# A change to a kernel

A Trainium2 kernel in raw Bass. Each change is traced through the code before it is run; then its result is given, and at the end why.

## The inputs

From the reference program:

~~~python
D_MODEL = 1024
BATCH = 1
SEQ = 512
DEPTH = 2
GRID_W = 64
Q_BLOCK = 128
ROPE_THETA = 10000.0
EPS = 1e-6
GQA_HEADS = 8
GQA_KV_HEADS = 2
GQA_GROUP = GQA_HEADS // GQA_KV_HEADS
GQA_HEAD_DIM = 64
GQA_WIDTH = GQA_HEADS * GQA_HEAD_DIM
GQA_KV_WIDTH = GQA_KV_HEADS * GQA_HEAD_DIM
MLA_HEADS = 8
MLA_Q_RANK = 256
MLA_KV_RANK = 128
MLA_NOPE_DIM = 64
MLA_ROPE_DIM = 32
MLA_V_DIM = 64
MLA_QK_DIM = MLA_NOPE_DIM + MLA_ROPE_DIM
MLA_WIDTH = MLA_HEADS * MLA_V_DIM
MIX_WIDTH = GQA_WIDTH + MLA_WIDTH
IN_SIZES = (GQA_WIDTH, GQA_KV_WIDTH, GQA_KV_WIDTH, MLA_Q_RANK, MLA_KV_RANK + MLA_ROPE_DIM)
IN_WIDTH = sum(IN_SIZES)
IN_OFFSETS = tuple(int(v) for v in np.cumsum(IN_SIZES)[:-1])
MEM_TOKENS = 256
MEM_HEADS = 4
MEM_HEAD_DIM = 128
MEM_WIDTH = MEM_HEADS * MEM_HEAD_DIM
N_EXPERTS = 16
EXPERT_FF = 512
EC_CAPACITY_FACTOR = 2
CTX_LEN = 256
N_GROUPS = 4
GROUP_W = D_MODEL // N_GROUPS
HEAD_DIM = 64
N_HEADS = GROUP_W // HEAD_DIM
NA_WIN_ROWS = 8
NA_WIN_COLS = 16
def setup_inputs(seed=0):
    out = dict(first_inputs(seed))
    for name, value in second_inputs(seed + 1).items():
        if name != "x":
            out[name + "_2"] = value
    return out
def setup_inputs(seed=0):
    import zlib
    import numpy as np
    out = dict(_drawn_inputs(seed))
    spreads = {}
    factors = {'gqa_q_norm': 3.982,
     'gqa_k_norm': 3.686,
     'mla_q_norm': 3.524,
     'out_norm_gqa': 2.927,
     'out_norm_mla': 3.155,
     'ln_mem': 8.0,
     'ln_mem_kv': 8.0,
     'ln_ffn': 3.695,
     'ln_final': 2.809,
     'norm1_g_2': 7.996,
     'norm2_g_2': 4.569,
     'na_rpb_2': 41.251,
     'sgu_ln_g_2': 8.0,
     'sgu_ln_b_2': 8.0,
     'sgu_b_2': 8.0,
     'diff_lq1_2': 8.0,
     'diff_lk1_2': 8.0,
     'diff_lq2_2': 8.0,
     'diff_lk2_2': 8.0,
     'diff_subln_g_2': 64.0,
     'final_g_2': 9.061}
    for name, (base, spread) in spreads.items():
        noise = np.random.default_rng([zlib.crc32(name.encode()), seed]).standard_normal(out[name].shape)
        drawn = base * np.exp(spread * noise) if base else spread * noise
        out[name] = __import__('jax').numpy.asarray(drawn.astype(out[name].dtype))
    for name, factor in factors.items():
        out[name] = (out[name] * factor).astype(out[name].dtype)
    return out
~~~

## The kernel

This version passes the check below. Parts that the changes do not touch are left out, as marked.

~~~python
import math
from contextlib import ExitStack
import numpy as np
import concourse.bass as bass
from concourse import mybir
from concourse.alu_op_type import AluOpType as ALU
F32 = mybir.dt.float32
F32R = mybir.dt.float32r
ACT = mybir.ActivationFunctionType
AX = mybir.AxisListType.X
ADD, MUL, SUB, MAX = ALU.add, ALU.mult, ALU.subtract, ALU.max
P = 128
D = 1024
KD = D // P
T = 512
TB = T // P
CT = 256
L = 2
# ... lines 19 to 161 left out
ENGINES = ("tensor_step", "vector_step", "scalar_step", "pool_step")
# ... lines 163 to 166 left out
        assert key not in self.at, key
        self.at[key] = value
    def after(self, key):
        sem, value = self.known[key] if self.known is not None else ("tensor_step", 1)
        return self.sems[sem], value
class Done:
    def __init__(self, steps, name):
        self.steps, self.name, self.count = steps, name, 0
    def __call__(self, *keys):
        self.count += 1
        for key in keys:
            self.steps.put(key, (self.name, self.count))
        return self.steps.sems[self.name], 1
    def meet(self, name):
        self.steps.put(("meet", name, self.name), (self.name, self.count))
        if self.steps.known is None:
            return []
        others = [self.steps.known["meet", name, o] for o in ENGINES if o != self.name]
        return [(self.steps.sems[o], value) for o, value in others if value > 0]
class Ring:
    def __init__(self, steps, name, slots):
        self.steps, self.name, self.slots, self.n, self.owner, self.former = steps, name, slots, 0, {}, None
    def take(self, key):
        slot = self.n % len(self.slots)
        self.n += 1
        self.former = self.free(self.owner[slot]) if slot in self.owner else None
        self.owner[slot] = key
        self.steps.put(("slot", self.name, key), slot)
        return self.slots[slot]
# ... lines 196 to 203 left out
    def get(self, key):
        known = self.steps.known
        return self.slots[0 if known is None else known[("slot", self.name, key)]]
# ... lines 207 to 209 left out
    def free(self, key):
        return ("free", self.name, key)
def build(nc, A, known):
    ctx = ExitStack()
    with ctx:
        def sem(name):
            return ctx.enter_context(nc.semaphore(name))
        tensor_step, vector_step, scalar_step, pool_step = (sem(n) for n in ENGINES)
        sems = dict(zip(ENGINES, (tensor_step, vector_step, scalar_step, pool_step)))
        st = Steps(known, sems)
        after = st.after
# ... lines 221 to 235 left out
        X = sb("x", KD * T)[:, :].rearrange("p (k t) -> p k t", k=KD)
# ... lines 237 to 278 left out
        PB = Ring(st, "PB", banks[0:6])
        PB.pairs = [p[:, :] for p in pairs[0:3]]
        PO = Ring(st, "PO", banks[6:8])
# ... lines 282 to 285 left out
        def packed(key, name, lead, i, *dims):
            at, n = BLOCKS[name][i]
            src = A[name]
            for z in lead:
                src = src[z]
# ... lines 291 to 375 left out
        WF = lambda key: ("free", "W", key)
# ... lines 377 to 410 left out
        for n, key in enumerate(load_order):
# ... lines 412 to 432 left out
        def common(c, tag, sq=3, sums=1):
            parts = dict(SQ=c.ring("SQ" + tag, sq, T), Y=c.ring("Y" + tag, 2, T), N=c(T), SUMS=c(sums, T))
            return dict(parts, AC=Ring(st, "AC" + tag, [parts["SUMS"][:, i, :] for i in range(sums)]))
        def summed_first(tag):
            if tag in (("mix", 1), ("n1x", 0)):
                return 4
            return KD - 1 if tag[0] in ("mem", "moe", "fin1", "fin2", "n2x", "n2c") or tag in (("n1x", 1), ("n1c", 1)) else 0
# ... lines 440 to 444 left out
        B = {}
# ... lines 446 to 484 left out
        C = c(KD, CT)
        vec2 = c(N2)
        ADA = [c(48, 2) for _ in range(L)]
# ... lines 488 to 566 left out
        def _(eng):
            for i in range(4):
                eng.dma_start(X[:, 2 * i:2 * i + 2, :], A["x"].rearrange("(k p) t -> p k t", p=P)[:, 2 * i:2 * i + 2, :]).then_inc(small["xin", i], 16)
            for key, src, dims in chunks:
# ... lines 571 to 573 left out
                eng.dma_start(w[:, 0:int(np.prod(dims))] if len(src.shape) == 2 else as_dims(w, dims), src).then_inc(w_sem[slot_of[key]], 16)
        @block.tensor
        def _(eng):
# ... lines 577 to 588 left out
            def joint3(keys, lhs, rhs, groups, n=T, needs_high=(), needs_low=(), frees=(), parts_of=None):
# ... lines 590 to 594 left out
                end = groups[-1][-1]
# ... lines 596 to 611 left out
            def halves(parts, j, ks=range(KD)):
                return [(parts[0][:, k, P * j:P * j + P], parts[1][:, k, P * j:P * j + P]) for k in ks]
            def tile3(key, lhs, rhs, n=T, free=(), needs=()):
                o = PB.take(key)[:, 0:n]
                if PB.former:
                    eng.wait_ge(*after(PB.former))
                for k, ((ah, al), (bh, bl)) in enumerate(zip(lhs, rhs)):
                    if needs:
                        eng.wait_ge(*after(needs[k]))
                    mm(o, ah, bh, k == 0, False)
                    mm(o, ah, bl, False, False)
                    i = mm(o, al, bh, False, k == len(lhs) - 1)
                i.then_inc(*done(("out", key), *free))
# ... lines 625 to 636 left out
            def norm_sum(tag, S, k, nk, ones, n=T, ring=PO):
                first = summed_first(tag)
                if k < first - 1:
                    return
                if first and k == first - 1:
                    eng.wait_ge(*after(("summed", tag)))
# ... lines 643 to 645 left out
                    mm(ring.get(("ms", tag))[:, 0:n], mat(ones), S["AC"].get(tag)[:, 0:n], True, False).then_inc(*done(S["AC"].free(tag)))
                    return
                eng.wait_ge(*after(("sq", tag, k)))
# ... lines 649 to 654 left out
                i.then_inc(*done(S["SQ"].free((tag, k)), *((("out", ("ms", tag)),) if k == nk - 1 else ())))
            def norm_sums(tag, S, ks, nk, ones, n=T, ring=PO):
                for k in ks:
                    norm_sum(tag, S, k, nk, ones, n, ring)
# ... lines 659 to 679 left out
            def values(us, S, V, blocks, okey, first, last, q):
# ... lines 681 to 693 left out
                i.then_inc(*done(*[turned(S, u).free(u) for u in us], *((("out", okey),) if last else ())))
# ... lines 695 to 708 left out
            def attend_blocks(pus, S, score, V, blocks, okey, nq, between=None, turn_lag=1, value_lag=2, late=False):
                for i in range(len(pus) + value_lag):
# ... lines 711 to 717 left out
                    if value_lag <= i:
                        pu = pus[i - value_lag]
                        us = heads_of(pu)
                        last = pu[3] == nq(pu) - 1
# ... lines 722 to 726 left out
            for l in range(L):
# ... lines 728 to 763 left out
                def gqa_score(pu):
# ... lines 765 to 768 left out
                    high, low = S["H5R"], S["L5R"]
# ... lines 770 to 790 left out
                        tile(("S", u), [S["QM"].get((l, h))[0:QK, q * P:q * P + P]], [S["KM"].get((l, h))[0:QK, :]],
                             free=(S["QM"].free((l, h)), S["KM"].free((l, h))) if q == TB - 1 else ())
# ... lines 793 to 854 left out
                    tile(("S", pu + (0,)), [S["QT"][:, j, q * P:q * P + P]], [S["KT"][:, j, :]], n=CT)
# ... lines 856 to 882 left out
                eng.wait_ge(*after(("summed", ("moe", l))))
                eng.wait_ge(*after(("sq", ("moe", l), KD - 1)))
# ... lines 885 to 891 left out
                i.then_inc(*done(("out", ("msr", l)), S["AC"].free(("moe", l)), S["SQ"].free((("moe", l), KD - 1))))
# ... lines 893 to 973 left out
                def turn_hidden(p):
# ... lines 975 to 980 left out
                    i.then_inc(*done(("out", ("ht", l, p)), S["HH"].free((l, p))))
# ... lines 982 to 1041 left out
            def norm_pairs(n, l, S, ks):
                for k in ks:
                    norm_sum((f"n{n}x", l), S, k, KD, "one1024")
                    if n == 1 or l == 0:
                        norm_sum((f"n{n}c", l), S, k, KD, "one1024", CT)
            for l in range(L):
# ... lines 1048 to 1057 left out
                def project(key, name, js=range(2), ctx_too=True, w=None, then=(), free=None):
                    w = weight_parts((name, l)) if w is None else w
                    then = list(then)
                    for j in js:
                        end = (WF((name, l)),) + ((free,) if free else ()) if j == 1 else ()
                        tile3((key, l, j), halves(w, j), HX, free=() if ctx_too else end)
                        for _ in range(1 + ctx_too):
                            if _:
                                tile3((key, l, j, "c"), halves(w, j), HC, CT, free=end)
# ... lines 1067 to 1070 left out
                def project_rows(key, name, nb, then=()):
                    w = weight_parts((name, l))
                    for c in range(nb):
                        tile3((key, l, c), [(S["HI"][:, k, c * P:c * P + P], S["HT"][:, k, c * P:c * P + P]) for k in range(KD)],
# ... lines 1075 to 1081 stand in the diff
                        for key in [("y2", l, g, j, i) for j in range(2) for i in range(1 + both)]:
                            eng.wait_ge(*after(key))
# ... lines 1084 to 1094 stand in the diff
                        ada(0, 1, k, PO)
                for cols, n, tag, P2 in (("", T, "n1x", HX), ("c", CT, "n1c", HC))[:1 + both]:
                    last = (WF(("w_four", l)),) if both == (cols == "c") else ()
                    joint3([("fa", l, j, "c") if cols else ("fa", l, j) for j in range(2)], [halves(wp, j) for j in range(2)], P2, [range(KD)], n,
                           [("hh", (tag, l), k) for k in range(KD)], [("h2", (tag, l), k) for k in range(KD)], [(), last], ("w_four", l))
# ... lines 1100 to 1113 left out
                if both:
                    norm_sums(("fin1",), S, range(KD), KD, "one1024")
# ... lines 1116 to 1213 left out
                def df_norm(j):
                    norm_sums(("od", l, j), S, range(1), 1, "head64", ring=PB)
                    if both:
                        norm_sums(("odc", l, j), S, range(1), 1, "head64", CT, PB)
# ... lines 1218 to 1225 left out
                for i in range(len(us) + DF_LAG + 1):
# ... lines 1227 to 1239 left out
                    if DF_LAG < i and us[i - DF_LAG - 1][4] == 1:
                        u = us[i - DF_LAG - 1]
                        values([u[:4] + (h,) for h in range(2)], S,
                               lambda u, c: S["V"][:, c + (TB if u[0] == "dc" else 0), 64 * (2 * u[2] + u[4]):64 * (2 * u[2] + u[4]) + 64],
                               6 if u[0] == "d" else 2, df_okey(u), u[3] == 0, df_ends(u), u[3])
# ... lines 1245 to 1252 stand in the diff
                def next_sums(ks):
                    if l:
                        norm_sums(("fin2",), B["fin2"], ks, KD, "one1024")
                    else:
                        norm_pairs(1, 1, B["four", 1], ks)
                for n, (kind, s, i) in enumerate(ff_chunks()):
# ... lines 1259 to 1265 left out
                    if kind == "ff1" and s == 0:
                        XP, CP = [[(S["HH"][:, k, cols], S["HL"][:, k, cols]) for k in range(KD)] for cols in (slice(0, T), slice(T, T + CT))]
                        ms = range(2 * i, 2 * i + 2)
                        if i == 0:
                            first = wh, wl
                            joint3([("f1", l, 0, m) for m in ms], [halves(first, m) for m in ms], XP, [range(KD)], T, [("hh", ("n2x", l), k) for k in range(KD)],
                                   [("h2", ("n2x", l), k) for k in range(KD)], [(), () if both else (WF(key),)])
                            continue
                        for m in ms:
                            tile3(("f1", l, 0, m), halves((wh, wl), m % 2), XP, free=(WF(key),) if m % 2 and not both else ())
                        if both:
                            joint3([("f1c", l, 0, m) for m in range(2)], [halves(first, m) for m in range(2)], CP, [range(KD)], CT, [("hh", ("n2c", l), k) for k in range(KD)],
                                   [("h2", ("n2c", l), k) for k in range(KD)], [(), (WF(("ff1", l, 0, 0)),)])
                            for m in ms:
                                tile3(("f1c", l, 0, m), halves((wh, wl), m % 2), CP, CT, free=(WF(key),) if m % 2 else ())
# ... lines 1281 to 1287 left out
                    else:
                        hid = S["HID"].get((l, s))
                        for m in range(4 * i, 4 * i + 4):
                            c = slice(P * (m % 4), P * (m % 4) + P)
                            for part, cols, N, tag in parts:
                                end = part == parts[-1][0] and m % 4 == 3
# ... lines 1294 to 1302 left out
        def _(eng):
# ... lines 1304 to 1310 left out
            def squares(tag, S, srcs, n=T, needs=None):
                for k, a in enumerate(srcs):
# ... lines 1313 to 1318 left out
                    act(s[:, 0:n], a, ACT.Square).then_inc(*done(("sq", tag, k)))
            def root(tag, S, ring=PO, n=T, bias=None):
                eng.wait_ge(*after(("out", ("ms", tag))))
                y = S["Y"].take(tag)[:, 0:n]
                if S["Y"].former:
                    eng.wait_ge(*after(S["Y"].former))
                act(y, ring.get(("ms", tag))[:, 0:n], ACT.Ln, bias=eps() if bias is None else bias).then_inc(*done())
                eng.wait_ge(scalar_step, done.count)
                act(y, y, ACT.Exp, scale=-0.5).then_inc(*done(("y", tag)))
                eng.wait_ge(scalar_step, done.count)
            def copy(dst, key, src, *keys, ring=PB, **k):
                eng.wait_ge(*after(("out", key)))
                act(dst, src, **k).then_inc(*done(ring.free(key), *keys))
# ... lines 1332 to 1375 left out
            def split_high(key):
# ... lines 1377 to 1379 left out
                act(parts_of(key)[0], raw_of(key)).then_inc(*done(("high", key)))
# ... lines 1381 to 1392 left out
            for l in range(L):
# ... lines 1394 to 1400 left out
                def high(t):
                    eng.wait_ge(*after(("rope", l, t)))
                    act(S["H5R"][:, t, :], S["TA"].get(("g", l, t))).then_inc(*done(("high5", l, t)))
                round_tiles([S["HH"][:, k, :] for k in range(KD)], [H[:, k, :] for k in range(KD)], lambda k: ("h", tag, k), lambda k: ("hh", tag, k))
# ... lines 1405 to 1473 left out
                for k in range(KD):
# ... lines 1475 to 1479 left out
                    act(s, X[:, k, :], ACT.Square).then_inc(*done(("sq", ("mem", l), k)))
# ... lines 1481 to 1488 left out
                        round_tiles([M["HH"][:, k, :] for k in range(KD)], [M["H"][:, k, :] for k in range(KD)], lambda k: ("h", ("mem", l), k), lambda k: ("hh", ("mem", l), k))
# ... lines 1490 to 1505 left out
                for k in range(KD):
                    eng.wait_ge(*after(("x", ("mem", l), k)))
                    act(B["moe", l]["H"][:, k, :], X[:, k, :], ACT.Copy, scale=v1("ln_ffn", l, k)).then_inc(*done(("xg", l, k)))
# ... lines 1509 to 1512 left out
                    act(s, X[:, k, :], ACT.Square).then_inc(*done(("sq", ("moe", l), k)))
# ... lines 1514 to 1577 left out
                if l:
# ... lines 1579 to 1581 left out
                    squares(("n1c", 0), S4, [C[:, k, :] for k in range(KD)], n=CT)
                    eng.wait_ge(*after(("final_scale",)))
                    for k in range(KD):
                        eng.wait_ge(*after(("x", ("moe", l), k)))
                        r, key = (S4["AC"], ("n1x", 0)) if k == 0 else (S4["SQ"], (("n1x", 0), k))
                        s = r.take(key)
                        if r.former:
                            eng.wait_ge(*after(r.former))
# ... lines 1590 to 1609 stand in the diff
                    cols = slice(0, T) if r == 0 else slice(T, T + CT)
                    for k in range(KD):
                        eng.wait_ge(*after(("h", tag, k)))
                        dst = H if parts is None else parts
                        act(dst[:, k, cols], H[:, k, cols], ACT.Identity, bias=ADA[l][:, (0 if n == 1 else 24) + k, r:r + 1]).then_inc(*done(("h2" if parts is None else "hh", tag, k)))
                    if then and r == 0:
                        then()
            def block_high(l, S):
                H, HI = S["H"], S["HI"]
                for r, tag in enumerate((("n1x", l), ("n1c", l))):
                    cols = slice(0, T) if r == 0 else slice(T, T + CT)
                    for k in range(KD):
                        eng.wait_ge(*after(("h", tag, k)))
                        act(HI[:, k, cols], H[:, k, cols], ACT.Identity, bias=ADA[l][:, k, r:r + 1]).then_inc(*done(("hh", tag, k)))
                eng.wait_ge(scalar_step, done.count)
                for k in range(KD):
                    act(H[:, k, cols], H[:, k, cols], ACT.Identity, bias=ADA[l][:, k, 1:2]).then_inc(*done(("hs", tag, k)))
# ... lines 1627 to 1634 left out
            for l in range(L):
# ... lines 1636 to 1685 left out
                def gelu_in(key, n):
# ... lines 1687 to 1695 left out
                    act(s, PB.get(key)[:, 0:n], ACT.Square).then_inc(*done(PB.free(key), ("gs", key)))
# ... lines 1697 to 1723 left out
                def high(dst, key, scale, j, i):
                    cols = (slice(0, T), slice(T, T + CT))[i]
                    eng.wait_ge(*after(("out", key)))
                    act(S[dst][:, j, cols], PB.get(key)[:, 0:(T, CT)[i]], scale=scale).then_inc(*done((key[0] + "h", l, j, i)))
# ... lines 1728 to 1751 left out
                def na_exps(pu):
# ... lines 1753 to 1757 left out
                    for u in heads_of(pu):
                        eng.wait_ge(*after(("nb", u)))
                        p, at = S["PR"].get(u), 2 * pu[3] + u[4]
                        src = p if pu[0] == "n" else PB.get(("Sc", u))[:, 0:CT]
# ... lines 1762 to 1843 left out
                        df_exp(us[i], 1)
                    if DF_LAG < i and df_ends(us[i - DF_LAG - 1]):
                        u = us[i - DF_LAG - 1]
                        shares(df_okey(u), S, u[3] + 1)
# ... lines 1848 to 1854 stand in the diff
                def high(n):
                    kind, s, i = order[n]
                    split_high((kind, l, s, i))
# ... lines 1858 to 1865 stand in the diff
                        ada_rows(1, a // KD - 1, PO)
                    if 0 < n < len(order) - 1:
                        high(n + 1)
                    if kind == "ff2":
                        continue
# ... lines 1871 to 1874 left out
                    for m in range(2 * i, 2 * i + 2):
# ... lines 1876 to 1884 left out
                        act(t[:, 0:N], t[:, 0:N], ACT.Square).then_inc(*done())
# ... lines 1886 to 1888 left out
            squares(("fin2",), S, [X[:, k, :] for k in range(KD)], needs=lambda k: ("x", ("ff", 1), k))
            root(("fin2",), S)
            for k in range(KD):
                eng.wait_ge(*after(("xo", k)))
                eng.dma_start(A["out"][k * P:(k + 1) * P, :], X[:, k, :]).then_inc(sems["out"], 16)
            eng.wait_ge(sems["out"], 16 * KD)
        @block.vector
        def _(eng):
            done = Done(st, "vector_step")
            meet = done.meet
            stt = lambda o, a, s, b, p, q: eng.scalar_tensor_tensor(out=o, in0=a, scalar=s, in1=b, op0=p, op1=q)
# ... lines 1900 to 1908 left out
            ts(final[:, KD:2 * KD], final[:, KD:2 * KD], EPS, None, ADD).then_inc(*done(("final_squares",)))
# ... lines 1910 to 1915 left out
            tt(s[0], s[0], s[1], ADD).then_inc(*done())
# ... lines 1917 to 1919 left out
            def newton(y, m, n, *keys, src_free=(), eps=EPS):
                stt(n, y, -0.5, y, MUL, MUL).then_inc(*done())
                eng.wait_ge(vector_step, done.count)
                stt(n, m, eps, n, ADD, MUL).then_inc(*done(*src_free))
                eng.wait_ge(vector_step, done.count)
                stt(y, n, 1.5, y, ADD, MUL).then_inc(*done(*keys))
# ... lines 1926 to 1931 left out
            def apply(tag, S, src, dst, gains, names, n=T, ring=PO, frees=()):
                y = rstd(tag, S, ring, n)
                for k in range(len(src)):
                    keys = names(k) + ((S["Y"].free(tag),) if k == len(src) - 1 else ()) + (tuple(frees[k]) if frees else ())
                    stt(dst[k], src[k], gains(k), y, MUL, MUL).then_inc(*done(*keys))
# ... lines 1937 to 1942 left out
                    eng.tensor_reduce(s[:, 0:1], PB.get(("S", u))[:, 0:n], AX, MAX, negate=True).then_inc(*done(("nb", u)))
# ... lines 1944 to 1950 left out
                    eng.tensor_copy(pt[:, 0:blocks, :], PB.get_pair(("T", u))[:, 0:blocks * P].rearrange("p (c q) -> p c q", c=blocks)).then_inc(*done(PB.free(("T", u)), ("pt", u, 0)))
# ... lines 1952 to 1982 left out
            def split_low(key):
                eng.wait_ge(*after(("high", key)))
                high, low = parts_of(key)
                tt(low, raw_of(key), high, SUB).then_inc(*done(("split", key)))
# ... lines 1987 to 1990 left out
            def add_x(stage, m, key):
                eng.wait_ge(*after(("out", key)))
                tt(X[:, m, :], X[:, m, :], PB.get(key), ADD).then_inc(*done(PB.free(key), ("x", stage, m)))
            for l in range(L):
# ... lines 1995 to 2012 left out
                def gqa_rope(t):
# ... lines 2014 to 2019 left out
                    tt(a, a, S["TBB"], ADD).then_inc(*done(("rope", l, t), S["QN"].free(("g", l, t))))
# ... lines 2021 to 2037 left out
                def mla_rope(h):
# ... lines 2039 to 2044 left out
                    tt(q[R, :], q[R, :], S["TBB"][R, :], ADD).then_inc(*done(("qmr", l, h)))
# ... lines 2046 to 2052 left out
                def mix_between(i):
# ... lines 2054 to 2059 left out
                    if i == 4:
# ... lines 2061 to 2064 left out
                        tt(K[R, :], K[R, :], S["TBB"][R, :], ADD).then_inc(*done(("ks", l)))
# ... lines 2066 to 2131 left out
                eng.tensor_reduce(SM[:, 1, :], S["EX"], AX, ADD).then_inc(*done())
# ... lines 2133 to 2157 left out
                stt(S["POS"], PB.get(key)[:, 0:TB * EXPERTS].rearrange("p (c e) -> p c e", c=TB), 1.0, S["MK"], ADD, MUL).then_inc(*done(PB.free(key)))
                eng.wait_ge(vector_step, done.count)
                ts(S["POS"], S["POS"], -1.0, None, ADD).then_inc(*done())
# ... lines 2161 to 2169 left out
                def gates(p):
                    key = ("gt", l, p)
                    eng.wait_ge(*after(("out", key)))
                    for hf in range(2):
                        r = slice(CAP * hf, CAP * hf + CAP)
                        eng.tensor_reduce(S["GT"][r, p:p + 1], PB.get(key)[r, 2 * hf:2 * hf + 2], AX, ADD).then_inc(*done(*((PB.free(key), key) if hf else ())))
                    eng.wait_ge(vector_step, done.count)
                def expert_low(p):
                    for ch in range(2):
                        cols, key = slice(512 * ch, 512 * ch + 512), ("y", l, p, ch)
                        eng.wait_ge(*after(("yh", l, p, ch)))
                        stt(S["YL"][:, cols], PB.get(key), S["GT"][:, p:p + 1], S["YH"][:, cols], MUL, SUB).then_inc(*done(PB.free(key), ("yc", l, p, ch)))
                def combine(p):
                    for k in range(KD):
                        key = ("sc", l, p, k)
                        eng.wait_ge(*after(("out", key)))
                        tt(X[:, k, :], X[:, k, :], PB.get(key), ADD).then_inc(*done(PB.free(key), *((("x", ("moe", l), k),) if p == PAIRS - 1 else ())))
                def conditions():
# ... lines 2188 to 2190 left out
                    for i in range(L):
                        lam = v2("lam", i, n=128).rearrange("p (a b) -> p a b", a=4)
                        for z in range(2):
                            tt(AD2[:, 32 * z:32 * z + 32], lam[:, 2 * z, :], lam[:, 2 * z + 1, :], MUL).then_inc(*done())
                            eng.wait_ge(vector_step, done.count)
                            eng.tensor_reduce(LAM[i][:, z:z + 1], AD2[:, 32 * z:32 * z + 32], AX, ADD).then_inc(*done(*((("lamd", i),) if z else ())))
                            eng.wait_ge(vector_step, done.count)
                def conditions_done():
                    flat = lambda a: a.rearrange("p a b -> p (a b)")
                    eng.wait_ge(*after(("ce",)))
                    stt(flat(CS), flat(CE), 1.0, v2("cond", n=16), ADD, MUL).then_inc(*done())
# ... lines 2202 to 2204 left out
                    for i in range(L):
# ... lines 2206 to 2210 left out
                        ts(s[:, 4:5], s[:, 4:5], -lam_init, None, ADD).then_inc(*done())
# ... lines 2212 to 2214 left out
                for p in range(PAIRS):
                    t = S["TH"].get((l, p))
                    eng.wait_ge(*after(("th", l, p)))
                    stt(t, t, 1.0, PB.get(("w_gate", l, p)), ADD, MUL).then_inc(*done(PB.free(("w_gate", l, p))))
# ... lines 2219 to 2221 left out
                    if S["HH"].former:
                        eng.wait_ge(*after(S["HH"].former))
                    stt(h, t, 0.5, PB.get(("w_up", l, p)), MUL, MUL).then_inc(*done(PB.free(("w_up", l, p)), S["TH"].free((l, p)), ("hh", l, p)))
# ... lines 2225 to 2239 left out
            def block_low(l, S):
                for k in range(KD):
                    eng.wait_ge(*after(("hh", ("n1x", l), k)))
                    stt(S["HT"][:, k, 0:T], S["H"][:, k, 0:T], ADA[l][:, k, 0:1], S["HI"][:, k, 0:T], ADD, SUB).then_inc(*done(("h2", ("n1x", l), k)))
            def mod_norm(n, l, S, H, both, parts=None, then=None):
                for r in range(2 if both else 1):
# ... lines 2246 to 2249 left out
                    for k in range(KD):
                        stt(H[:, k, cols], (X, C)[r][:, k, :], (G1, G2)[n - 1][l][:, k, r:r + 1], y, MUL, MUL).then_inc(*done(("h", tag, k), *((S["Y"].free(tag),) if k == KD - 1 else ())))
                    for k in range(KD if n == 2 else 0):
                        eng.wait_ge(*after(("hh", tag, k)))
                        stt(parts["HL"][:, k, cols], H[:, k, cols], ADA[l][:, 24 + k, r:r + 1], parts["HH"][:, k, cols], ADD, SUB).then_inc(*done(("h2", tag, k)))
# ... lines 2255 to 2258 left out
            def ada_columns(l, q, ring):
                key = ("adT", l, q)
                eng.wait_ge(*after(("out", key)))
                src = ring.get(key).rearrange("p (c g r) -> p g c r", c=4, g=4)
                for r in range(2):
                    tt(ADA[l][:, 16 * q:16 * q + 16, r].rearrange("p (g c) -> p g c", g=4), src[:, :, :, r], v2("ada_b", l, 16 * q, n=16).rearrange("p (g c) -> p g c", g=4), ADD).then_inc(*done(*((ring.free(key),) if r else ())))
                    eng.wait_ge(vector_step, done.count)
            def ada_gain(l, n):
                g, at, name = ((G1, 8, "norm1"), (G2, 32, "norm2"))[n - 1]
                for r in range(2):
                    stt(g[l][:, :, r], ADA[l][:, at:at + 8, r], 1.0, v2(name, l, n=8), ADD, MUL).then_inc(*done(*((("adag", l, n),) if r else ())))
                eng.wait_ge(vector_step, done.count)
            for l in range(L):
# ... lines 2272 to 2278 left out
                else:
# ... lines 2280 to 2286 left out
                    for k in range(KD):
                        stt(S["H"][:, k, 0:T], X[:, k, :], final[:, 2 * KD + k:2 * KD + k + 1], y, MUL, MUL).then_inc(*done(("h", tag, k), *((S["Y"].free(tag),) if k == KD - 1 else ())))
                    split_low(("w_four", 0))
                    block_low(0, S)
                    tag = ("n1c", 0)
                    for k in range(KD):
# ... lines 2293 to 2305 stand in the diff
                def branch_low(g, js=range(2)):
                    for j in js:
                        for i in range(1 + both):
                            cols = (slice(0, T), slice(T, T + CT))[i]
                            eng.wait_ge(*after(("yh", l, g, j, i)))
                            tt(S["YL"][:, j, cols], S["YG"][:, j, cols], S["YH"][g][:, j, cols], SUB).then_inc(*done(("y2", l, g, j, i)))
                for i in range(1 + both):
# ... lines 2313 to 2317 left out
                    if both and i == 0:
                        apply(("fin1",), S, [X[:, k, :] for k in range(KD)], [X[:, k, :] for k in range(KD)], lambda k: v1("ln_final", None, k), lambda k: (("x", "fin1", k),))
# ... lines 2320 to 2323 left out
                def gelu_a(key, n):
                    eng.wait_ge(*after(("gs", key)))
                    s, x = S["GS"].get(key)[:, 0:n], S["XH"].get(key)[:, 0:n]
                    ts(s, s, 0.044715, 1.0, MUL, ADD).then_inc(*done())
# ... lines 2328 to 2330 left out
                def gelu_b(key, n, dst):
                    eng.wait_ge(*after(("gh", key)))
                    s, x = S["GS"].get(key)[:, 0:n], S["XH"].get(key)[:, 0:n]
                    stt(dst, s, 1.0, x, ADD, MUL).then_inc(*done(S["GS"].free(key), S["XH"].free(key)))
# ... lines 2335 to 2360 left out
                for c in range(nb):
# ... lines 2362 to 2366 left out
                    tt(v, v, v2("sgu_beta", l, n=256), ADD).then_inc(*done(("vs", l, c)))
# ... lines 2368 to 2370 left out
                def low(dst, high, key, scale, j, i):
# ... lines 2372 to 2374 left out
                    stt(S[dst][:, j, cols], PB.get(key)[:, 0:(T, CT)[i]], scale, S[high][:, j, cols], MUL, SUB).then_inc(*done(PB.free(key), (key[0] + "l", l, j, i)))
# ... lines 2376 to 2381 left out
                for j in range(2):
                    for i in range(1 + both):
# ... lines 2384 to 2388 left out
                        tt(S["TM"][:, 0:n * P].rearrange("p (c q) -> p c q", c=n), PB.get(key)[:, 0:n * P].rearrange("p (c q) -> p c q", c=n), bias, ADD).then_inc(*done(PB.free(key)))
# ... lines 2390 to 2423 left out
                        eng.tensor_tensor_reduce(p[:, 0:T], PB.get(("S", u)), S["BM"].get(u), -1.0, 3.0e38, ADD, ALU.min,
                                                 s[:, 0:1]).then_inc(*done(PB.free(("S", u)), S["BM"].free(u)))
# ... lines 2426 to 2439 left out
                def df_rope(n, j):
# ... lines 2441 to 2446 left out
                    tt(S["Q"][:, j, 0:T] if n == "dq" else a, a, S["TBB"], ADD).then_inc(*done(S["QR"].free((l, n, j)), *keys))
                    eng.wait_ge(vector_step, done.count)
                def df_low(j):
                    high, low, key = S["KH"], S["KL"], ("dk", l, j, "c")
                    eng.wait_ge(*after(("dkh", l, j, 1)))
                    tt(low[:, j, T:T + CT], PB.get(key)[:, 0:CT], high[:, j, T:T + CT], SUB).then_inc(*done(PB.free(key), ("dkl", l, j, 1)))
                    eng.wait_ge(*after(("dkh", l, j, 0)))
                    tt(low[:, j, 0:T], S["TA"].get((l, "dk", j)), high[:, j, 0:T], SUB).then_inc(*done(("dkl", l, j, 0), S["TA"].free((l, "dk", j))))
# ... lines 2455 to 2463 left out
                def df_join(u):
# ... lines 2465 to 2469 left out
                    stt(s[:, 4:5], s[:, 3:4], S["RS"].get(df_okey(u))[:, at:at + 1], LAM[l][:, 4:5], MUL, MUL).then_inc(*done())
                    eng.wait_ge(vector_step, done.count)
                    p, q = S["PR"].get((u, 0))[:, 0:n], S["PR"].get((u, 1))[:, 0:n]
                    stt(p, q, s[:, 4:5], p, MUL, ADD).then_inc(*done(("p", u), S["ST"].free(u), S["PR"].free((u, 1))))
# ... lines 2474 to 2503 left out
                        u = us[i - DF_LAG - 2]
                        c = int(u[0] == "dc")
                        out_scaled(df_okey(u), S, (T, CT)[c], S["YG"][:, u[2], (slice(0, T), slice(T, T + CT))[c]], ("od2", l, u[2], c))
                split_low(("w_out", l, 3))
# ... lines 2508 to 2516 stand in the diff
                    split_low((kind, l, s, i))
                order = list(ff_chunks())
                mod_norm(2, l, S, S["H"], both, S, lambda: low(1))
                for n, (kind, s, i) in enumerate(order):
# ... lines 2521 to 2525 left out
                    if kind == "ff1":
# ... lines 2527 to 2531 left out
                        continue
                    for m in range(4 * i, 4 * i + 4):
                        key = ("f2", l, s, m)
                        eng.wait_ge(*after(("out", key)))
                        stt(X[:, m, :], PB.get(key), ADA[l][:, 40 + m, 0:1], X[:, m, :], MUL, ADD).then_inc(*done(PB.free(key), *((("x", ("ff", l), m),) if s == SLABS - 1 else ())))
                        if both:
                            key = ("f2c", l, s, m)
                            eng.wait_ge(*after(("out", key)))
                            stt(C[:, m, :], PB.get(key)[:, 0:CT], ADA[l][:, 40 + m, 1:2], C[:, m, :], MUL, ADD).then_inc(*done(PB.free(key), *((("c", ("ff", l), m),) if s == SLABS - 1 else ())))
# ... lines 2541 to 2545 left out
            apply(tag, S, [X[:, k, :] for k in range(KD)], [X[:, k, :] for k in range(KD)], lambda k: v2("final", None, k), lambda k: (("xo", k),))
        @block.gpsimd
        def _(eng):
            done = Done(st, "pool_step")
# ... lines 2550 to 2552 left out
            def cosine(key, rkey, S, tab_c, rows=P, ring="QR"):
                eng.wait_ge(*after(key))
                a = S["TA"].take(rkey)[0:rows, :]
                if S["TA"].former:
# ... lines 2557 to 2572 stand in the diff
                    eng.wait_ge(*after(("hs", ("n1c", l), k)))
                    eng.tensor_tensor(S["HT"][:, k, cols], S["H"][:, k, cols], S["HI"][:, k, cols], SUB).then_inc(*done(("h2", ("n1c", l), k)))
            for l in range(L):
                S = B["mix", l]
# ... lines 2577 to 2582 left out
                for h in range(HQ):
# ... lines 2584 to 2586 left out
                    eng.wait_ge(pool_step, done.count)
# ... lines 2588 to 2590 left out
                add_squares(S, [(("mem", l), T)])
                for other in meet(("mem", l)):
                    eng.wait_ge(*other)
                add_squares(B["mem", l], [(("moe", l), T)])
# ... lines 2595 to 2603 left out
                if l:
                    eng.dma_start(vec2, A["vec2"]).then_inc(small[("vec2",)], 16)
                    eng.dma_start(C, A["ctx"].rearrange("(k p) t -> p k t", p=P)).then_inc(small[("ctx",)], 16)
# ... lines 2607 to 2613 left out
            for l in range(L):
# ... lines 2615 to 2639 left out
                def alone_queries(us):
                    eng.wait_ge(pool_step, done.count)
                    for u in us:
# ... lines 2643 to 2645 left out
                        for half in range(2):
# ... lines 2647 to 2653 left out
                            eng.wait_ge(pool_step, done.count)
                            eng.tensor_tensor(alone[r, 1, :], S["Q"][r, j, at:at + P], alone[r, 0, :], SUB).then_inc(*done(("qz", u, half)))
                us = df_units(l)
                for j in range(2):
                    for n in ("dq", "dk"):
                        cosine(("dqr", l, n, j), (l, n, j), S, S["TAB"][:, 0, :])
                    if j == 0:
# ... lines 2661 to 2667 stand in the diff
    return st.at
def small_vectors(v):
    f = np.float32
    def tiles(a):
# ... lines 2672 to 2676 left out
    for l in range(L):
        for name, src in (("ln_mix", "ln_mix"), ("mla_q", "mla_q_norm"), ("mla_kv", "mla_kv_norm"), ("out_g", "out_norm_gqa"),
                          ("out_m", "out_norm_mla"), ("ln_mem", "ln_mem"), ("ln_mkv", "ln_mem_kv"), ("ln_ffn", "ln_ffn")):
            put(one, V1[name, l], tiles(v[src][l][HEAD_ROWS] if name == "out_g" else v[src][l]))
# ... lines 2681 to 2699 left out
def kernel(**inputs):
# ... lines 2701 to 2716 left out
    def program(known):
        nc = bacc.Bacc("TRN2", target_bir_lowering=False, num_devices=1)
        A = {n[3:]: nc.dram_tensor(n, a.shape, F32, kind="ExternalInput").ap() for n, a in arrays.items()}
        A["out"] = nc.dram_tensor("out_x", (D, T), F32, kind="ExternalOutput").ap()
# ... lines 2721 to 2726 left out
~~~

## The check

Each version is built for the chip and then run in the instruction-level simulator with its race detector on. The run must end, and the outputs must be finite and agree with the reference within bounds. A version can fail by a data race, a semaphore race, a deadlock, NaN or inf, wrong values, a read of memory that it has not written, or a refusal by the build. The simulator fills memory that was never written with NaN and refuses most reads of bytes that still belong to an earlier tile. The race detector takes semaphore waits and drains, with what follows from them, as order. Queue order serves between TensorE's matmuls and transposes, except in the row-tile case below; on another engine it does not order a compute instruction's write after an earlier compute instruction's read, whatever the distance. It also counts as data races, when nothing orders them, two engines on one PSUM bank and 32-partition quadrant, reads included; two matmuls from different row tiles of one tiling mode into one bank and quadrant; and two Pool instructions in which different Q7 cores both read or both write the same 16 partitions, the cores being counted from each operand's start partition. A wait on an engine's compute instruction covers its earlier compute instructions. Most reads of SBUF or PSUM bytes last written under another tensor's name are refused, padding included.

## Change 1, to the kernel above

~~~diff
--- before.py
+++ after.py
@@ -1075,7 +1075,7 @@
                               [(w[0][:, k, :], w[1][:, k, :]) for k in range(KD)], 256, free=(WF((name, l)),) if c == nb - 1 else ())
                         if c < len(then) and then[c]:
                             then[c]()
-                def out_proj(g, ms=range(KD)):
+                def out_proj(g, ms=range(KD), sides=(0, 1) if both else (0,)):
                     YP = [[(S["YH"][g][:, k, cols], S["YL"][:, k, cols]) for k in range(2)] for cols in (slice(0, T), slice(T, T + CT))]
                     if ms[0] == 0:
                         wcur[0] = weight_parts(("w_out", l, g))
@@ -1084,11 +1084,10 @@
                     w = wcur[0]
                     for m in ms:
                         end = (WF(("w_out", l, g)),) if m == KD - 1 else ()
-                        tile3(("o2", l, g, m), halves(w, m, range(2)), YP[0], free=() if both else end)
-                        if both:
+                        if 0 in sides:
+                            tile3(("o2", l, g, m), halves(w, m, range(2)), YP[0], free=() if both else end)
+                        if 1 in sides:
                             tile3(("o2c", l, g, m), halves(w, m, range(2)), YP[1], CT, free=end)
-                        if g == 3 and m >= 2:
-                            norm_pairs(2, l, S, [m - 2])
                 wp = weight_parts(("w_four", l), "high")
                 if both:
                     for k in range(AHEAD):
@@ -1245,8 +1244,16 @@
                         if df_ends(u):
                             shares(df_okey(u), S, u[3] + 1, 2)
                 df_norm(1)
-                out_proj(3)
-                norm_pairs(2, l, S, range(KD - 2, KD))
+                if both:
+                    out_proj(3, range(2))
+                    out_proj(3, range(2, KD), (0,))
+                    out_proj(3, range(2, 6), (1,))
+                    norm_sums(("n2x", l), S, range(KD - 2, KD), KD, "one1024")
+                    out_proj(3, range(6, KD), (1,))
+                    norm_sums(("n2c", l), B["ff", l], range(KD - 2, KD), KD, "one1024", CT)
+                else:
+                    out_proj(3)
+                    norm_sums(("n2x", l), S, range(KD - 2, KD), KD, "one1024")
                 meet(("ff", l))
                 S = B["ff", l]
                 parts = (("", slice(0, T), T, "n2x"), ("c", slice(T, T + CT), CT, "n2c"))[:1 + both]
@@ -1590,20 +1597,21 @@
                         act(s, X[:, k, :], ACT.Square, scale=final[:, k:k + 1]).then_inc(*done(("sq", ("n1x", 0), k)))
                 else:
                     squares(("mix", 1), S, [X[:, k, :] for k in range(KD)], needs=lambda k: ("x", ("moe", l), k))
+            def mod_square(n, l, S, k, r):
+                key = ((f"n{n}{'xc'[r]}", l), k)
+                stage = ("ff", 0) if n == 1 else ("o2", l)
+                eng.wait_ge(*after(("xc"[r], stage, k)))
+                ring, rkey = (S["AC"], key[0]) if k == 0 and summed_first(key[0]) else (S["SQ"], key)
+                s = ring.take(rkey)
+                if ring.former:
+                    eng.wait_ge(*after(ring.former))
+                act(s[:, 0:(T, CT)[r]], (X, C)[r][:, k, :], ACT.Square).then_inc(*done(("sq",) + key))
             def mod_squares(n, l, S, both):
                 if n == 1:
                     split_high(("w_four", l))
-                src = ("x", ("ff", 0)) if n == 1 else ("x", ("o2", l))
-                csrc = ("c", ("ff", 0)) if n == 1 else ("c", ("o2", l))
                 for k in range(KD):
                     for r in range(1 + both):
-                        key = ((f"n{n}{'xc'[r]}", l), k)
-                        eng.wait_ge(*after((src, csrc)[r] + (k,)))
-                        ring, rkey = (S["AC"], key[0]) if k == 0 and summed_first(key[0]) else (S["SQ"], key)
-                        s = ring.take(rkey)
-                        if ring.former:
-                            eng.wait_ge(*after(ring.former))
-                        act(s[:, 0:(T, CT)[r]], (X, C)[r][:, k, :], ACT.Square).then_inc(*done(("sq",) + key))
+                        mod_square(n, l, S, k, r)
             def mod_shift(n, l, H, both, parts=None, then=None):
                 for r in range(2 if both else 1):
                     tag = (f"n{n}{'xc'[r]}", l)
@@ -1848,7 +1856,16 @@
                 df_squares(1)
                 df_roots(1)
                 branch_high(3, [1])
-                mod_squares(2, l, S, both)
+                F = B["ff", l]
+                if both:
+                    for k in range(2):
+                        mod_square(2, l, S, k, 0)
+                        mod_square(2, l, F, k, 1)
+                for k in range(2 * both, KD):
+                    mod_square(2, l, S, k, 0)
+                if both:
+                    for k in range(2, 5):
+                        mod_square(2, l, F, k, 1)
                 for other in meet(("ff", l)):
                     eng.wait_ge(*other)
                 S = B["ff", l]
@@ -1858,8 +1875,13 @@
                 order = list(ff_chunks())
                 root(("n2x", l), S)
                 if both:
-                    root(("n2c", l), S, n=CT)
-                mod_shift(2, l, S["H"], both, S["HH"], lambda: high(1))
+                    for k in range(5, KD):
+                        mod_square(2, l, S, k, 1)
+                def between():
+                    if both:
+                        root(("n2c", l), S, n=CT)
+                    high(1)
+                mod_shift(2, l, S["H"], both, S["HH"], between)
                 for n, (kind, s, i) in enumerate(order):
                     a = n - 1 - ADA_AT
                     if l == 0 and a > 0 and a % KD == 0 and a <= 3 * KD:
@@ -2293,13 +2315,14 @@
                         stt(S["H"][:, k, T:T + CT], C[:, k, :], G1[0][:, k, 1:2], yc, MUL, MUL).then_inc(*done(("h", tag, k), *((S["Y"].free(tag),) if k == KD - 1 else ())))
                 split_low(("w_u", l))
                 nb = 6 if both else 4
-                def add_out(g, ms=range(KD)):
+                def add_out(g, ms=range(KD), sides=(0, 1) if both else (0,)):
                     last = g == 3
                     for m in ms:
                         key = ("o2", l, g, m)
-                        eng.wait_ge(*after(("out", key)))
-                        stt(X[:, m, :], PB.get(key), ADA[l][:, 16 + m, 0:1], X[:, m, :], MUL, ADD).then_inc(*done(PB.free(key), *((("x", ("o2", l), m),) if last else ())))
-                        if both:
+                        if 0 in sides:
+                            eng.wait_ge(*after(("out", key)))
+                            stt(X[:, m, :], PB.get(key), ADA[l][:, 16 + m, 0:1], X[:, m, :], MUL, ADD).then_inc(*done(PB.free(key), *((("x", ("o2", l), m),) if last else ())))
+                        if 1 in sides:
                             key = ("o2c", l, g, m)
                             eng.wait_ge(*after(("out", key)))
                             stt(C[:, m, :], PB.get(key)[:, 0:CT], ADA[l][:, 16 + m, 1:2], C[:, m, :], MUL, ADD).then_inc(*done(PB.free(key), *((("c", ("o2", l), m),) if last else ())))
@@ -2508,9 +2531,16 @@
                 df_post(1)
                 branch_low(3, [1])
                 split_low(("ff1", l, 0, 0))
-                add_out(3)
+                if both:
+                    add_out(3, range(2))
+                    add_out(3, range(2, KD), (0,))
+                    add_out(3, range(2, 6), (1,))
+                else:
+                    add_out(3)
                 for other in meet(("ff", l)):
                     eng.wait_ge(*other)
+                if both:
+                    add_out(3, range(6, KD), (1,))
                 S = B["ff", l]
                 def low(n):
                     kind, s, i = order[n]
@@ -2557,16 +2587,18 @@
                     eng.wait_ge(*after(S["TA"].former))
                 eng.tensor_tensor(a, S[ring].get(rkey)[0:rows, :], tab_c[0:rows, :], MUL).then_inc(*done(("ta", rkey)))
                 eng.wait_ge(pool_step, done.count)
+            def add_square(S, tag, n, k):
+                last = k == summed_first(tag) - 1
+                if k == 1:
+                    eng.wait_ge(*after(("sq", tag, 0)))
+                eng.wait_ge(*after(("sq", tag, k)))
+                a = S["AC"].get(tag)[:, 0:n]
+                eng.tensor_tensor(a, a, S["SQ"].get((tag, k))[:, 0:n], ADD).then_inc(*done(S["SQ"].free((tag, k)), *((("summed", tag),) if last else ())))
+                eng.wait_ge(pool_step, done.count)
             def add_squares(S, tags):
-                first = summed_first(tags[0][0])
-                for k in range(1, first):
+                for k in range(1, summed_first(tags[0][0])):
                     for tag, n in tags:
-                        if k == 1:
-                            eng.wait_ge(*after(("sq", tag, 0)))
-                        eng.wait_ge(*after(("sq", tag, k)))
-                        a = S["AC"].get(tag)[:, 0:n]
-                        eng.tensor_tensor(a, a, S["SQ"].get((tag, k))[:, 0:n], ADD).then_inc(*done(S["SQ"].free((tag, k)), *((("summed", tag),) if k == first - 1 else ())))
-                        eng.wait_ge(pool_step, done.count)
+                        add_square(S, tag, n, k)
             def context_low(l):
                 S, cols = B["four", l], slice(T, T + CT)
                 for k in range(KD):
@@ -2661,7 +2693,17 @@
                         alone_queries(us[:3])
                         eng.wait_ge(pool_step, done.count)
                 alone_queries(us[3:])
-                add_squares(S, [(("n2x", l), T), (("n2c", l), CT)][:2 - l])
+                if l == 0:
+                    add_square(S, ("n2x", l), T, 1)
+                    add_square(B["ff", l], ("n2c", l), CT, 1)
+                    for k in range(2, KD - 1):
+                        add_square(S, ("n2x", l), T, k)
+                    for other in meet(("ff", l)):
+                        eng.wait_ge(*other)
+                    for k in range(2, KD - 1):
+                        add_square(B["ff", l], ("n2c", l), CT, k)
+                    continue
+                add_squares(S, [(("n2x", l), T)])
                 for other in meet(("ff", l)):
                     eng.wait_ge(*other)
             add_squares(B["fin2"], [(("fin2",), T)])
~~~

### Trace

1. The hunks, in the diff's order.
 - Tensor `out_proj`: a `sides` argument selects the x tile (`"o2"`) and the c tile (`"o2c"`), both in the PB ring. The interleaved `norm_pairs(2, ...)` is removed.
 - Tensor, layer tail: with `both`, calls run x and c for m 0..1, x for 2..7, c for 2..5, sums of `n2x`, c for 6..7, then sums of `n2c` taken from `B["ff", l]`. `meet(("ff", l))` follows.
 - Scalar `mod_square`: one square taken out of `mod_squares`; rings SQ and AC.
 - Scalar tail: `n2c` squares go to `F = B["ff", l]`. k = 0..4 come before the meet and k = 5..7 after it. `root(("n2c", l))` moves into `between`.
 - Vector `add_out`: a `sides` argument. The tail puts c for m 6..7 after the meet.
 - Pool `add_square`: one addition taken out of `add_squares`. The tail puts `n2c` additions for k = 2..6 after the meet.

2. Tile order between tensor and vector. Tensor takes PB slots in the order x0, c0, x1, c1, x2..x7, c2..c5, c6, c7. Vector frees them in the order x0, c0, x1, c1, x2..x7, c2..c5, then c6, c7 after its meet. PB has six slots, `banks[0:6]`, so a seventh take waits on the oldest owner, which vector frees first. The weight free `end` is set at m == 7; with `both` it is passed only to the c tile, and c7 is the last user. `wcur[0]` is loaded in the first call, where `ms[0] == 0`, and kept by the later ones. The tile order closes.

3. The `n2x` sums. `summed_first(("n2x", 0))` gives KD - 1 = 7. In `norm_sum`, k = 6 equals `first - 1`, so `eng.wait_ge(*after(("summed", tag)))` runs and the AC matmul follows. k = 7 then waits for `("sq", ("n2x", 0), 7)`. Calling only `range(6, 8)` skips nothing, since smaller k return at `if k < first - 1`.
 - Pool adds `n2x` k = 1, then `n2c` k = 1, then `n2x` k = 2..6. The last of these carries `("summed", ("n2x", 0))`.
 - The interposed `n2c` k = 1 needs squares 0 and 1 of C. Those need `("c", ("o2", 0), 0)` and `(..., 1)`, which vector posts in its first `add_out(3, range(2))`.
 - None of this waits on a meet, so the `n2x` sum can complete.

4. The early `n2c` squares in scalar. k = 0 goes to `F["AC"]` and k = 1..4 go to `F["SQ"]`. With the default three slots, k = 4 reuses k = 1's slot, which pool's early `n2c` addition frees. k = 2, 3 and 4 then hold all three slots until pool adds them. C for m = 2..4 comes from vector's third call, before vector's meet. So scalar can reach its own meet wait. Whether F's SQ and AC bytes are shared with a live buffer of `B["four", l]` rests on the layout lines left out, so that question stays open.

5. What a meet waits for. `Done.meet` runs `self.steps.put(("meet", name, self.name), (self.name, self.count))` and returns the other engines' recorded pairs. The threshold is therefore the count of all increments that the engine's code has issued up to the call. Tensor's call is the bare `meet(("ff", l))`, so it records a count and waits for nothing. Scalar, vector and pool each loop `for other in meet(("ff", l)): eng.wait_ge(*other)`, so each waits for tensor's recorded count.

6. What tensor's recorded count includes in layer 0. The `both` branch ends with `norm_sums(("n2c", l), B["ff", l], range(KD - 2, KD), KD, "one1024", CT)`, and the meet stands after it. Let N be `tensor_step` before that call.
 - k = 6 ends in `.then_inc(*done(S["AC"].free(tag)))`, count N + 1.
 - k = 7 ends in `i.then_inc(*done(S["SQ"].free((tag, k)), ...))`, count N + 2.
 - The meet records N + 2.

 The three other engines thus wait for `tensor_step >= N + 2`.

7. Can tensor reach N + 1? The k = 6 call first waits for `("summed", ("n2c", 0))`. In `add_square` that key is put only where `last = k == summed_first(tag) - 1`, that is, at k = 6. Pool's code for l == 0 is:
 - `add_square(B["ff", l], ("n2c", l), CT, 1)`, early;
 - `n2x` for k = 2..6;
 - `for other in meet(("ff", l)): eng.wait_ge(*other)`;
 - `for k in range(2, KD - 1): add_square(B["ff", l], ("n2c", l), CT, k)`.

 The k = 6 addition of `n2c` stands behind the wait for `tensor_step >= N + 2`. Tensor waits for pool's k = 6 addition before it can give N + 1, and pool waits for N + 2 before it makes that addition. This is a closed cycle of two engines.

8. Could another increment open the cycle? `tensor_step` is raised by tensor's own instructions in program order, and tensor is held at the k = 6 wait, so later instructions cannot raise it. Two further arms of the cycle exist.
 - k = 7 needs `("sq", ("n2c", 0), 7)`, and scalar makes squares 5..7 in `for k in range(5, KD): mod_square(2, l, S, k, 1)`, after its meet wait on N + 2.
 - Squares 6 and 7 need C rows 6 and 7, which vector writes in `add_out(3, range(6, KD), (1,))`, after its own meet wait on N + 2.

 All three waiting engines stand behind a count that tensor can give only after their later work. In the removed code the `n2c` squares, additions and sums all came before each engine's meet, so the old order had no such edge.

9. Layer 1 and the remaining places. With `both` false, only `n2x` sums precede the meet and pool adds them with `add_squares` before its meet, so layer 1 adds no cycle. In scalar's tail, `root(("n2x", l), S)` needs only the `n2x` sum, and `between` runs after the x half of `mod_shift`, so neither matters once layer 0 stops. The names `S["AC"]` and `S["SQ"]` agree across engines for `n2c`: scalar, pool and tensor all use `B["ff", 0]`.

10. Weighing. The tensor–pool cycle over `("summed", ("n2c", 0))` and `("meet", ("ff", 0), "tensor_step")` arises on every schedule, because both waits are unconditional in layer 0. The possible overlap of F's early squares with live buffers rests on unseen layout and ranks below it. The forecast is that tensor, pool, scalar and vector all stop near the end of layer 0's output projection, and the run ends in a deadlock.

Verdict before the run: it deadlocks (chance of passing: 3 in 100).

### Result

The version deadlocked.

~~~text
DeadlockException: Deadlock detected!
simulate(): machine quiescent with 6 timeline(s) still parked — deadlock:
  Core 0: PL waits for PE, PE waits for PL.
  Core 0: PL is stuck at I-28663 (EventSemaphore, just before kernel.py:2596): tensor_step (Sem100) is 1309 and must be >= 1311. PE I-11350 (Matmult, kernel.py:625) would add 1, but comes 1 instruction after I-11349, where PE is stuck; 522 more instructions would add to it.
  Core 0: PE is stuck at I-11349 (EventSemaphore, just before kernel.py:625): pool_step (Sem103) is 194 and must be >= 199. PL I-28665 (TensorTensor, kernel.py:2596) would add 1, but comes 2 instructions after I-28663, where PL is stuck; 105 more instructions would add to it.
  Core 0: SP is stuck at I-610 (DMACopy, kernel.py:574): tensor_step (Sem100) is 1309 and must be >= 1317. PE I-11350 (Matmult, kernel.py:625) would add 1, but comes 1 instruction after I-11349, where PE is stuck; 522 more instructions would add to it.
  Core 0: ACT is stuck at I-21684 (Activation, kernel.py:1313): pool_step (Sem103) is 194 and must be >= 195. PL I-28665 (TensorTensor, kernel.py:2596) would add 1, but comes 2 instructions after I-28663, where PL is stuck; 105 more instructions would add to it.
  Core 0: DVE is stuck at I-26634 (EventSemaphore, just before kernel.py:1921): tensor_step (Sem100) is 1309 and must be >= 1311. PE I-11350 (Matmult, kernel.py:625) would add 1, but comes 1 instruction after I-11349, where PE is stuck; 522 more instructions would add to it.
~~~

## Trying a fix

Steps 6 and 7 found the PE–PL cycle: 1309 against 1311, 194 against 199. ACT's `pool_step >= 195` is `n2c` k = 2, demanded before its meet: F likely has under three SQ slots, against step 4. Repair: tensor meets before `n2c` sums; pool adds k = 2..4 before meeting.

~~~diff
--- before.py
+++ after.py
@@ -1251,9 +1251,10 @@
                     norm_sums(("n2x", l), S, range(KD - 2, KD), KD, "one1024")
                     out_proj(3, range(6, KD), (1,))
-                    norm_sums(("n2c", l), B["ff", l], range(KD - 2, KD), KD, "one1024", CT)
                 else:
                     out_proj(3)
                     norm_sums(("n2x", l), S, range(KD - 2, KD), KD, "one1024")
                 meet(("ff", l))
+                if both:
+                    norm_sums(("n2c", l), B["ff", l], range(KD - 2, KD), KD, "one1024", CT)
                 S = B["ff", l]
                 parts = (("", slice(0, T), T, "n2x"), ("c", slice(T, T + CT), CT, "n2c"))[:1 + both]
@@ -2699,7 +2700,9 @@
                     for k in range(2, KD - 1):
                         add_square(S, ("n2x", l), T, k)
+                    for k in range(2, 5):
+                        add_square(B["ff", l], ("n2c", l), CT, k)
                     for other in meet(("ff", l)):
                         eng.wait_ge(*other)
-                    for k in range(2, KD - 1):
+                    for k in range(5, KD - 1):
                         add_square(B["ff", l], ("n2c", l), CT, k)
                     continue
~~~

Tensor's recorded count falls to 1309, which needs no later work of the others. Pool's additions for k = 2..4 need only squares and C rows made before the meets, and they free scalar's slots whatever the ring length. Tensor's last reads of the old layout still precede its meet. The main risk is that F's early SQ or AC bytes overlap a buffer still in use, which the deadlock may have hidden. Chance of passing: 77 in 100.

The patched version passed the check.

The run confirms that the two hunks together end both waits and leave the outputs right; it was made in the simulator, not on a chip, and neither hunk was tested alone. "F likely has under three SQ slots" is inferred from ACT's wait, since F's ring is built in left-out lines, but the reorder holds whatever the slot count. The patch cures the fault. It gives up pool's `n2c` additions k = 2..4 after its meet, for which scalar and vector now wait at their own meets.

## Why change 1 failed

The deciding rule is in the code: `meet` records all increments issued so far, and the others wait for them. So a recorded count must hold nothing that needs another engine's work after that engine's own wait. The second fault has the mirrored rule: an engine must be able to reach its meet, so the former owner of a ring slot that it takes before the meet must not be freed only after another engine's meet wait, since that wait includes the first engine's own count. In the kernel before the change, all `n2c` squares, additions and sums preceded each engine's `meet(("ff", 0))`. A chip would hang too: the Trainium skill's page on debugging hangs names unsatisfiable semaphore waits as a cause.

The trace in hindsight. The forecast of a deadlock was right, and step 7 decided it.

Step 4 is false in "With the default three slots, k = 4 reuses k = 1's slot", "k = 2, 3 and 4 then hold all three slots until pool adds them" and "So scalar can reach its own meet wait". The default was a guess, since F's ring is built in left-out lines. Scalar is parked before its meet on the free of k = 2's square, which fits two slots (k = 4 takes that slot) or one (k = 3 does), but not three. The pool–scalar cycle was thereby missed.

For the same reason step 8's "All three waiting engines stand behind a count that tensor can give only after their later work" holds in the run for pool and vector only: scalar stopped earlier, on pool's count.

Step 4's doubt about shared bytes is settled for the simulator: the patched version keeps those early squares and passed.

To carry over. When work is moved across a counted meeting point, check for each engine that its recorded count holds no increment that needs another engine's work after that engine's meet wait, ring-slot frees included.
